# A change to a kernel

A Trainium2 kernel in raw Bass. Each change is traced through the code before it is run; then its result is given, and at the end why.

## The inputs

From the reference program:

~~~python
D_MODEL = 1024
BATCH = 1
SEQ = 256
DEPTH = 2
DEC_BATCH = 8
DEC_SEQ = 1
PAST_LEN = 256
PAGE_SIZE = 128
D_POOL = D_MODEL // 2
POOL_WINDOWS = (2, 4, 8, 16)
POOL_GROUP = D_POOL // len(POOL_WINDOWS)
POOL_HIST = max(POOL_WINDOWS) - 1
D_CONV = D_MODEL // 2
CONV_WIDTH = 3
HEAD_DIM = 64
N_HEADS = D_MODEL // HEAD_DIM
N_KV = 4
GROUP = N_HEADS // N_KV
D_ATTN = N_HEADS * HEAD_DIM
D_KV = N_KV * HEAD_DIM
ROT_DIM = HEAD_DIM // 4
ROPE_THETA = 500000.0
CMP_LEN = 32
CMP_STRIDE = 16
SEL_LEN = 64
N_SEL = 8
WINDOW = 512
Q_BLOCK = 64
FORCE_SCORE = 1.0e4
LN_EPS = 1e-5
ALPHA = (2 * DEPTH) ** 0.25
BETA = (8 * DEPTH) ** -0.25
IN_SIZES = (D_POOL, D_POOL,
            D_CONV, D_CONV, D_CONV, D_CONV,
            D_ATTN, D_KV, D_KV, D_KV, D_KV, D_KV, D_KV, 3 * N_HEADS, D_ATTN,
            3 * D_MODEL)
D_IN = sum(IN_SIZES)
kernel_name = 'nsa_pool_conv_gated_hybrid_step'
~~~

The reference program's inputs, by name, type and shape:

~~~text
x_prompt: float32 [1, 256, 1024]
x_sample: float32 [8, 1, 1024]
cache_k_cmp: float32 [2, 20, 128, 4, 64]
cache_v_cmp: float32 [2, 20, 128, 4, 64]
cache_k_sel: float32 [2, 20, 128, 4, 64]
cache_v_sel: float32 [2, 20, 128, 4, 64]
page_table: int32 [8, 2]
state_k_win: float32 [2, 8, 256, 4, 64]
state_v_win: float32 [2, 8, 256, 4, 64]
state_pool: float32 [2, 8, 15, 512]
state_conv: float32 [2, 8, 2, 512]
w_in: float32 [2, 1024, 9776]
pool_w: float32 [2, 4, 128, 128]
pool_scale: float32 [2, 512]
conv_w: float32 [2, 3, 512]
cmp_pe: float32 [2, 2, 32, 64]
cmp_w: float32 [2, 2, 2048, 64]
proj_a: float32 [2, 512, 1024]
proj_b: float32 [2, 512, 1024]
proj_c: float32 [2, 1024, 1024]
w_out: float32 [2, 1024, 1024]
ln_g: float32 [2, 1024]
ln_b: float32 [2, 1024]
~~~

## The kernel

This version passes the check below. Parts that the changes do not touch are left out, as marked.

~~~python
from contextlib import ExitStack
import numpy as np
import concourse.bass as bass
from concourse import mybir
F32 = mybir.dt.float32
F32R = mybir.dt.float32r
BF16 = mybir.dt.bfloat16
I32 = mybir.dt.int32
ALU = mybir.AluOpType
ACT = mybir.ActivationFunctionType
AX_X = mybir.AxisListType.X
P = 128
DEPTH = 2
D_MODEL = 1024
SEQ = 256
NB = 8
T = SEQ + NB
PAST = 256
KEYS = PAST + 1
HD = 64
HEADS = 16
PAIRS = HEADS // 2
GP = 2
R = 4
CT = 16
TAPS = 32
CMP_CACHED = NB * 2 * 4 * P // 2
CMP_OWN = 2 * 4 * SEQ // 2
NC = 15
KT8 = D_MODEL // P
ALPHA = (2 * DEPTH) ** 0.25
EPS = 1e-5
QK = HD ** -0.5
MASKED = -1.0e30
FLOOR = -1.0e29
WINDOWS = (2, 4, 8, 16)
HIST = 15
KC, VC, KS, KW, VS, VW, Q, NG = 0, 2, 4, 6, 8, 10, 12, 20
PU, CB, CC, CX, PZ, CZ, AZ = 21, 25, 29, 33, 37, 41, 45
KEPT = 53
LATE = 38
Y_A_HI, Y_B_HI, Y_C_HI, M_HI = VS, CZ, KC, AZ
LATE_PV = 46
ROPED = [KS, KS + 1, KW, KW + 1] + list(range(Q, Q + 8))
ROPE_PAIRS = [KS, KW] + list(range(Q, Q + 8, 2))
RING = 5
K_HI, Q_HI = 2, 6
WARM = 11
PRM = {}
_at = 0
for _name, _n in (("pool_scale", 4), ("conv_w", 12), ("ln_g", 8), ("ln_b", 8), ("pe_k", CT), ("pe_v", CT),
                  ("pool_hist", 4 * NB * HIST), ("conv_hist", 4 * 2 * NB), ("pool_w", 4 * P)):
    PRM[_name] = (_at, _n)
    _at += _n
N_PRM = _at
CST = {}
_at = 0
for _name, _n in (("rope_c", T), ("rope_s", T), ("cmp_c", CT), ("cmp_s", CT), ("ident", P), ("perm", P),
                  ("mask_pick", 2 * P), ("mask_rows", HD), ("cmp_mask", 2 * CT), ("own_row", NB), ("own_head", 4 * P),
                  ("inv_count", 4 * CT), ("gate_head", HEADS), ("gate_type", 3),
                  ("own_pick", GP * 2 * HD)):
    CST[_name] = (_at, _n)
    _at += _n
N_CST = _at
ST_PP, ST_PS, ST_CP, ST_CS, N_ST = 0, 60, 540, 548, 612
FIRST_TILES = [*range(KC, VS), *range(Q, NG + 1), *range(VS, Q), *range(NG + 1, 25)]
COMPRESS_STEPS = (
    {16: [("cmp_k", 0)], 18: [("cmp_sum", 0), ("cmp_v", 0)], 19: [("cmp_rope", 0)], 21: [("cmp_sum", 1)]},
    {10: [("cmp_k", 0)], 12: [("cmp_v", 0)], 13: [("cmp_sum", 0)], 16: [("cmp_rope", 0)], 18: [("cmp_sum", 1)]})
AFTER_PLACE = {
    8: [("cmp_swap", 0)], 9: [("rope", 0)], 10: [("cmp_swap", 1)], 11: [("rope", 1)], 13: [("rope", 2)],
    15: [("rope", 3)], 17: [("gate_in", 0), ("rope", 4)], 18: [("gates", 0)], 19: [("rope", 5)], 20: [("k_split", 0)],
    21: [("cmp_scores", 0)], 22: [("cmp_vrows", 0), ("q_split", 0), ("cmp_back", 0)],
    23: [("v_rows", 0), ("v_rows", 1), ("v_new_in", 0)], 24: [("cmp_soft", 0), ("v_new", 0)]}
AFTER_OUT = {1: [("shift", 0)], 3: [("square", 0), ("square", 1)], 4: [("square", 2), ("square", 3)],
             5: [("square", 4)], 6: [("square", 5)]}
def make_order(l):
    order = []
    for n, tile in enumerate(FIRST_TILES):
        order += [("dense", tile)] + AFTER_PLACE.get(n, [])
        order += COMPRESS_STEPS[l].get(n, [])
        if l and n in (2, 3):
            order.append(("pre_out", n - 2))
    nxt = 25
    for p in range(PAIRS):
        order.append(("scores", p))
        if p == 0:
            order.append(("cmp_sums", 0))
# ... lines 89 to 133 left out
POOL_AFTER = (2, 3, 4, 6, 7, 9, 10, 12)
CMP_PV_AFTER = (3, 5)
GATE_RING = 3
COPIES = 4
Y_PARTS = [(CB, Y_B_HI, 4), (PU, Y_A_HI, 4)] + [(Q + 2 * n, Y_C_HI + 2 * n, 2) for n in range(4)]
ORDERS = [make_order(l) for l in range(DEPTH)]
STEPS = [(l, step, i) for l in range(DEPTH) for step, i in ORDERS[l]]
_silu = [s for s in ORDERS[0] if s[0] == "silu" or s[0] == "dense" and s[1] >= AZ]
SIGMOIDS, SIGMOIDS_BEFORE = len(_silu), {s: n + 1 for n, s in enumerate(_silu)}
SLOTS_OF_STEP = {"dense": 1, "cmp_k": 1, "cmp_v": 1, "gate": 1, "merge": 2, "out": 1, "pre_k": 1, "pre_v": 1}
COMPRESS = ("cmp_k", "cmp_v", "pre_k", "pre_v")
SLOT_OF, SLOTS, SPLIT_SLOTS = {}, 0, []
# ... lines 146 to 151 left out
SPLIT_NO = {n: d for d, n in enumerate(SPLIT_SLOTS)}
SPLITS = len(SPLIT_SLOTS)
HI_RING = 3
D0, D1, SA, SB, PT0, PT1, OT, MI = range(8)
def banks_of(l, step, i):
    if step in ("pre_k", "pre_v"):
        return [] if i else [(PT0, PT1)[step == "pre_v"]]
    if l and step in ("cmp_k", "cmp_v"):
        return [(SB, PT0)[step == "cmp_v"]]
    if step == "dense":
        return [(FIRST_TILES.index(i) if i < len(FIRST_TILES) else i) % 2]
# ... lines 163 to 182 left out
    if step == "one_pv":
        return [OT] if i else []
    return {"v_new": [OT], "cmp_k": [SA, SB], "gates": [MI], "centre": [PT0, PT1, OT, MI],
            "cmp_v": [OT, PT0], "cmp_rope": [MI],
            "cmp_vrows": [SB], "cmp_scores": [SA], "cmp_back": [PT1], "cmp_turn": [PT0], "one_cmp_scores": [SB],
            "one_cmp_turn": [MI], "one_out": [MI]}.get(step, [])
def plan_fills():
    fill, total = {}, [0] * 8
    for l, step, i in STEPS:
        for j, b in enumerate(banks_of(l, step, i)):
            total[b] += 1
            fill[l, step, i, j] = (b, total[b])
    return fill
FILL = plan_fills()
BY_SLOT = set(SLOTS_OF_STEP)
def filled_count(l, step, i, j):
    bank, k = FILL[l, step, i, j]
    return bank, sum(1 for (_, s, _, _), (b, m) in FILL.items() if b == bank and m <= k and s not in BY_SLOT)
def plan_splits():
# ... lines 202 to 206 left out
    for l in range(DEPTH):
        for p in range(PAIRS):
            split[l, "scores", p] = split.pop((l, "dense", 25 + 2 * p))
        for n, tile in enumerate(FIRST_TILES):
            for step, i in COMPRESS_STEPS[l].get(n, []):
                if step in ("cmp_k", "cmp_v"):
                    split[l, step, i] = split.pop((l, "dense", FIRST_TILES[n + 1]))
        split[l, "norm", 0] = split[l, "out", KT8 - 1]
        split[l, "out", KT8 - 1], split[l, "out", KT8 - 2] = split[l, "out", KT8 - 2], []
    return split
SPLIT_AT = plan_splits()
SWAP_AFTER = {SLOT_OF[l, "dense", n + 1] + 1: (l, n) for l in range(DEPTH) for n in [KC, VC] + ROPE_PAIRS}
PARAMS_AT = {SLOT_OF[l, "dense", RING]: l for l in range(DEPTH)}
CROSS_AFTER = {SLOT_OF[l, step, 0] + l: (l, n) for l in range(DEPTH) for n, step in enumerate(("cmp_k", "cmp_v"))}
ROPE_Z = [0, 2, 0, 2, 4, 6]
VECTOR_STEPS = 100
def trunk(nc, x_in, weights, params, consts, pages, kcmp, vcmp, ksel, vsel, kwin, vwin,
          y_out, kv_out, state_out, kwin_out, vwin_out):
    n_pool = kcmp.shape[1]
    with ExitStack() as ctx:
        def sb(name, shape, dt=F32):
            return ctx.enter_context(nc.sbuf_tensor(name, shape, dt))
        def sem(name):
            return ctx.enter_context(nc.semaphore(name))
        bank = [ctx.enter_context(nc.psum_tensor(f"bank{b}", [P, 512], F32)) for b in range(8)]
        def shared(name, shape, at, dt=F32R):
            return nc.alloc_sbuf_tensor_at(name, shape, dt, offset=at)
# ... lines 234 to 248 left out
        cache_a = sb("cache_a", [P, 10 * GP * PAST])
        cache_b = sb("cache_b", [P, 10 * GP * PAST])
        prm = sb("prm", [P, N_PRM])
        cst = sb("cst", [P, N_CST])
        page = sb("page", [1, NB * 2], I32)
        mask_pick = sb("mask_pick", [P, 2, P], BF16)
        mask_rows = sb("mask_rows", [P, HD], BF16)
        ones = sb("ones", [P, P])
        less_ones = sb("less_ones", [P, P])
        eps = sb("eps", [P, 1])
        v_rows = sb("v_rows", [P, 2, 4 * P])
# ... lines 260 to 291 left out
        NE = HIST + SEQ
# ... lines 293 to 309 left out
        g = h[:, CC:CC + 3 * GATE_RING, :].rearrange("p (a j) t -> p a j t", j=3)
        probs_flat = probs[:, :, :].rearrange("p a n -> p (a n)")
        cs = mf[:, KT8 * T - 32 * CT:KT8 * T].rearrange("p (n c) -> p n c", c=CT)
        cs_t = probs_flat[:, 0:GP * SEQ]
        tap_view = [c[:, 0:CMP_CACHED].rearrange("p (n s m) -> p s n m", s=KT8, m=32) for c in (cache_a, cache_b)]
        own_rows = [c[:, CMP_CACHED:CMP_CACHED + CMP_OWN].rearrange("p (s u m) -> p s u m", s=KT8, u=2)
                    for c in (cache_a, cache_b)]
        p_one = probs_flat[:, 0:2 * KEYS].rearrange("p (a n) -> p a n", a=2)
        p_one_t = probs_t[:, :, :, :].rearrange("p a b n -> p (a b n)")[:, 0:4 * P].rearrange("p (a n) -> p a n", a=2)
        o_one = probs_flat[:, 768:768 + 2 * GP * P]
        cmp_view = [c[:, 0:CMP_CACHED].rearrange("p (s t) -> p s t", t=4 * HD) for c in (cache_a, cache_b)]
        k_one = cache_a[:, 0:NB * GP * KEYS].rearrange("p (b g t) -> p b g t", b=NB, g=GP)
        v_one = cache_b[:, 0:NB * 2 * 2 * P].rearrange("p (b t n) -> p b t n", b=NB, t=2)
        def c(name):
            at, n = CST[name]
            return cst[:, at:at + n]
        def pr(name, i=0, n=None):
            at, size = PRM[name]
            return prm[:, at + i:at + i + (size if n is None else n)]
        ident, perm = c("ident"), c("perm")
        consts_loaded, pages_loaded = sem("consts_loaded"), sem("pages_loaded")
        x_loaded = [sem(f"x_pair{k}_loaded") for k in range(KT8 // 2)]
        params_loaded = sem("params_loaded")
        landed = [sem(f"weight_landed{s}") for s in range(RING)]
        cmp_k_landed, cmp_v_landed = sem("cmp_k_landed"), sem("cmp_v_landed")
        sel_k_landed, sel_v_landed = sem("sel_k_landed"), sem("sel_v_landed")
        win_k_landed, win_v_landed = sem("win_k_landed"), sem("win_v_landed")
        slots_done = sem("slots_done")
        x_ready = sem("x_ready")
        x_hi_ready = sem("x_hi_ready")
        w_hi_ready, w_lo_ready = sem("w_hi_ready"), sem("w_lo_ready")
        second_hi_ready = sem("second_hi_ready")
        output_ready, last_ready, centered = sem("output_ready"), sem("last_ready"), sem("centered")
        scaled, residual = sem("scaled"), sem("residual")
        filled = [sem(f"bank{b}_filled") for b in range(8)]
        emptied = [sem(f"bank{b}_emptied") for b in range(8)]
        tables_ready = sem("tables_ready")
        ones_ready = sem("ones_ready")
        vector_step = sem("vector_step")
        roped = sem("roped")
        z_clear = sem("z_clear")
        rope_landed = [sem(f"rope_halves{u}_landed") for u in range(len(ROPE_PAIRS))]
        own_landed = [sem("own_k_halves_landed"), sem("own_v_halves_landed")]
        cmp_in_ready, cmp_swapped = sem("cmp_in_ready"), sem("cmp_swapped")
        other_landed = [sem("other_k_halves_landed"), sem("other_v_halves_landed")]
        v_new_ready = sem("v_new_ready")
        gate_d_ready = sem("gate_d_ready")
        cmp_out_ready = sem("cmp_out_ready")
        kc_ready, kc_summed = sem("kc_ready"), sem("kc_summed")
        cmp_shifted, cmp_exped, cmp_probs = sem("cmp_shifted"), sem("cmp_exped"), sem("cmp_probs")
        max_ready, probs_ready = sem("max_ready"), sem("probs_ready")
        early_odd, late_even = sem("early_odd_scores"), sem("late_even_scores")
        k_hi_ready, k_split = sem("k_hi_ready"), sem("k_split")
        q_hi_ready, q_split = sem("q_hi_ready"), sem("q_split")
        q_pad_clear, q_pad_ready = sem("q_pad_clear"), sem("q_pad_ready")
        k_new_ready = sem("k_new_ready")
        one_max_ready, one_exped, one_probs = sem("one_max_ready"), sem("one_exped"), sem("one_probs")
        sel_v_used = sem("sel_v_used")
        sigmoids = sem("sigmoids")
        pooled, convolved = sem("pooled"), sem("convolved")
        y_ready = sem("y_ready")
# ... lines 371 to 383 left out
        def wait_slot(eng, l, step, i, j=None):
            s = SLOT_OF[l, step, i] + (SLOTS_OF_STEP[step] - 1 if j is None else j)
            eng.wait_ge(slots_done, RING + s + 1)
        def wait_filled(eng, l, step, i, j=0):
            b, k = filled_count(l, step, i, j)
            eng.wait_ge(filled[b], k)
        def wait_emptied(eng, l, step, i, j=0):
            b, k = FILL[l, step, i, j]
            eng.wait_ge(emptied[b], k)
        @block.sync
        def _(sp):
            def load(row, i):
                return sp.dma_start(ring[:, i % RING, :, :], weights[row].rearrange("a p (k n) -> (a p) k n", k=KT8)
                                    ).then_inc(landed[i % RING], 16)
            def swap(l, first):
                for n in (first, first + 1):
                    wait_emptied(sp, l, "dense", n)
                if first in ROPE_PAIRS:
                    u = ROPE_PAIRS.index(first)
                    if u == 0:
                        sp.wait_ge(z_clear, 1)
                    if 2 <= u < 4:
                        sp.wait_ge(roped, l * len(ROPED) + 2 * (u - 1))
# ... lines 407 to 413 left out
                else:
                    if first == KC:
                        sp.wait_ge(z_clear, 1)
                    dst = 4 if first == KC else 6
                    for at in (0, HD):
                        sp.dma_start(z[HD - at:2 * HD - at, dst:dst + 2, 0:SEQ], h[at:at + HD, first:first + 2, 0:SEQ]
                                     ).then_inc(own_landed[first // VC], 16)
            def cross(l, which):
                for j in range(1 if l else 2):
                    wait_emptied(sp, l, ("cmp_k", "cmp_v")[which], 0, j)
                if l:
                    wait_emptied(sp, l - 1, ("pre_k", "pre_v")[which], 0)
                for at in (0, HD):
                    sp.dma_start(other[HD - at:2 * HD - at, which], halves[at:at + HD, which]
                                 ).then_inc(other_landed[which], 16)
# ... lines 429 to 433 left out
            for n in range(2, SLOTS):
# ... lines 435 to 442 left out
                if n in PARAMS_AT:
                    l = PARAMS_AT[n]
                    sp.wait_ge(x_ready, (l + 1) * (KT8 // 2))
                    sp.dma_start(prm[:, :], params[l]).then_inc(params_loaded, 16)
            for k in range(KT8 // 2):
                part = slice(2 * k, 2 * k + 2)
                if k < KT8 // 2 - 1:
                    sp.wait_ge(output_ready, k + 1)
                if k >= KT8 // 2 - 2:
                    sp.wait_ge(last_ready, k - KT8 // 2 + 3)
                sp.dma_start(y_out[:, part, :], m[:, part, :]).then_inc(y_stored, 16)
            sp.wait_ge(y_stored, KT8 // 2 * 16)
        @block.gpsimd
        def _(pool):
            pool.dma_start(page[:, :], pages).then_inc(pages_loaded, 16)
            pool.memset(ones[:, :], 1.0 / D_MODEL).then_inc(ones_ready, 1)
            pool.memset(eps[:, :], EPS)
            pool.memset(zf, 0.0).then_inc(z_clear, 1)
            for which in range(2):
                pool.memset(own_rows[which][:, :, 1, :], 0.0)
            for t in (kc_all, vc_all, kc_bd):
                dims = " ".join("abcd"[:len(t.shape) - 1])
                pool.memset(t[tuple(slice(None) for _ in t.shape)].rearrange(f"p {dims} -> p ({dims})"), 0.0)
            pool.memset(p_cmp[:, :], 0.0)
            pool.memset(less_ones[:, :], -1.0 / D_MODEL)
            pool.wait_ge(landed[RING - 1], 16)
            pool.dma_start(cst[:, :], consts).then_inc(consts_loaded, 16)
            pool.wait_ge(consts_loaded, 16)
            pool.tensor_copy(mask_pick[:, :, :], c("mask_pick").rearrange("p (a n) -> p a n", a=2))
            pool.tensor_copy(mask_rows[:, :], c("mask_rows")).then_inc(tables_ready, 1)
            pool.wait_ge(pages_loaded, 16)
            def load_pages(l, cache, dst_of, landed_sem):
                with pool.Fori(0, NB) as b:
                    for half in range(2):
                        pg = pool.value_load(page[0:1, bass.ds(b * 2 + half, 1)], min_val=0, max_val=n_pool - 1)
                        pool.dma_start(dst_of(b, half), cache[bass.ds(l, 1), bass.ds(pg, 1)].rearrange(
                            "a b p n -> (a b p) n" if len(cache.shape) == 4 else "a b p g n -> (a b p) g n")
                            ).then_inc(landed_sem, 16)
            def cmp_dst(view):
                return lambda b, half: view[:, bass.ds(b * 2 + half, 1), :].rearrange("p s t -> p (s t)")
            def go():
                pool.sem_inc(pool_goes, 1)
            for l in range(DEPTH):
                if l == 0:
                    pool.wait_ge(x_ready, KT8 // 2)
                    go()
                    load_pages(l, kcmp, cmp_dst(cmp_view[0]), cmp_k_landed)
                    load_pages(l, vcmp, cmp_dst(cmp_view[1]), cmp_v_landed)
                pool.wait_ge(roped, l * len(ROPED) + 4)
                go()
                pool.dma_start(kv_out[bass.ds(l, 1), :, 0:VS].rearrange("a p n t -> (a p) n t"), h[:, 0:VS, :]
                               ).then_inc(k_stored, 16)
                pool.wait_ge(max_ready, l * HEADS + 2)
                wait_slot(pool, l, "cmp_k", 0)
                go()
                load_pages(l, ksel, lambda b, half: k_one[:, bass.ds(b, 1), :, half * P:half * P + P].rearrange(
                    "p s g t -> p (s g) t"), sel_k_landed)
                for n in range(VS, Q):
                    wait_emptied(pool, l, "dense", n)
                go()
                pool.dma_start(kv_out[bass.ds(l, 1), :, VS:Q].rearrange("a p n t -> (a p) n t"), h[:, VS:Q, :]
                               ).then_inc(v_stored, 16)
                wait_slot(pool, l, "cmp_v", 0)
                go()
                load_pages(l, vsel, lambda b, half: v_one[:, bass.ds(b, 1), half, :].rearrange(
                    "p s n -> p (s n)"), sel_v_landed)
                pool.wait_ge(x_hi_ready, (l + 1) * (KT8 // 2))
                pool.wait_ge(roped, (l + 1) * len(ROPED))
                go()
                pool.memset(zf[:, 0:NB * GP * 32], 0.0).then_inc(q_pad_clear, 1)
                pool.wait_ge(q_pad_clear, l + 1)
                go()
                for g2 in range(2):
                    rows = slice(g2 * HD, g2 * HD + HD)
# ... lines 517 to 525 left out
                pool.wait_ge(state_ready, 2 * l + 1)
                go()
                pool.tensor_copy(state[:, ST_PP:ST_PS].rearrange("p (g t) -> p g t", g=4),
                                 pu_ext[:, :, SEQ:SEQ + HIST])
                pool.tensor_copy(state[:, ST_PS:ST_CP].rearrange("p (g b t) -> p g b t", g=4, b=NB),
                                 pu_one[:, :, :, 1:HIST + 1]).then_inc(state_staged, 1)
                for n in range(COPIES):
                    pool.wait_ge(max_ready, l * HEADS + HEADS - 2 * (COPIES - n) + 2)
                    go()
                    rows = slice(n * P // COPIES, (n + 1) * P // COPIES)
                    pool.dma_start(kwin_out[l, rows], kwin[l, rows]).then_inc(win_copied, 16)
                    pool.dma_start(vwin_out[l, rows], vwin[l, rows]).then_inc(win_copied, 16)
                wait_filled(pool, l, "one_scores", 0)
                go()
                pool.dma_start(k_one[:, :, :, 0:PAST].rearrange("p b g t -> p (b g) t"),
                               kwin[bass.ds(l, 1)].rearrange("a p n t -> (a p) n t")).then_inc(win_k_landed, 16)
                pool.wait_ge(state_ready, 2 * l + 2)
                go()
                pool.tensor_copy(state[:, ST_CP:ST_CS].rearrange("p (g t) -> p g t", g=4), hc_ext[:, :, SEQ:SEQ + 2])
                pool.tensor_copy(state[:, ST_CS:N_ST].rearrange("p (g j b) -> p g j b", g=4, j=2),
                                 hc_one[:, :, 1:3, :]).then_inc(state_staged, 1)
                pool.wait_ge(state_staged, 2 * l + 2)
                go()
                pool.dma_start(state_out[l], state[:, :]).then_inc(state_stored, 16)
                pool.wait_ge(sel_v_used, l + 1)
                go()
                pool.dma_start(v_one.rearrange("p b t n -> p (b t n)"),
                               vwin[bass.ds(l, 1)].rearrange("a p n -> (a p) n")).then_inc(win_v_landed, 16)
                if l + 1 < DEPTH:
                    wait_filled(pool, l, "one_scores", 1)
                    wait_emptied(pool, l, "merge", 0)
                    go()
                    load_pages(l + 1, kcmp, cmp_dst(cmp_view[0]), cmp_k_landed)
                    wait_filled(pool, l, "one_pv", 1)
                    go()
                    load_pages(l + 1, vcmp, cmp_dst(cmp_view[1]), cmp_v_landed)
                for i in range(1, KT8 - 1):
                    if i == 1:
                        pool.wait_ge(shifted, l + 1)
                    else:
                        wait_emptied(pool, l, "out", i)
                    go()
                    pool.tensor_tensor(z_sum, z_sum if i > 1 else z[:, 0, :], z[:, i, :], ALU.add).then_inc(z_summed, 1)
                    pool.wait_ge(squared, l * KT8 + i + 1)
                    go()
                    pool.tensor_tensor(h[:, 0, :], h[:, 0, :], h[:, i, :], ALU.add).then_inc(squares_summed, 1)
                    pool.wait_ge(z_summed, l * (KT8 - 2) + i)
                    pool.wait_ge(squares_summed, l * (KT8 - 2) + i)
            wait_emptied(pool, DEPTH - 1, "out", KT8 - 1)
            go()
            pool.tensor_tensor(z_all, z_sum, z[:, KT8 - 1, :], ALU.add).then_inc(all_summed, 1)
            pool.wait_ge(win_copied, 2 * COPIES * DEPTH * 16)
# ... lines 578 to 581 left out
        def _(pe):
            pe.sem_inc(slots_done, RING)
            def keep_warm(times, columns):
                for n in range(times):
                    pe.matmul(bank[OT][:, 0:columns], ones[:, :], c("rope_c")[:, 0:columns] if columns > P else ones[:, :],
                              start=True, stop=True)
            pe.wait_ge(ones_ready, 1)
            keep_warm(WARM, P)
            for l in range(DEPTH):
                def weight(i):
                    s = i % RING
                    pe.wait_ge(landed[s], (i // RING + 1) * 16)
                    return ring[:, s]
                def split_weight_at(i):
                    d = SPLIT_NO[i]
                    pe.wait_ge(w_lo_ready, d + 1)
                    return w_hi[:, d % HI_RING], w_lo[:, i % RING]
                def out_bank(step, i, j=0):
                    b, k = FILL[l, step, i, j]
                    if k > 1:
                        pe.wait_ge(emptied[b], k - 1)
                    return bank[b]
                def done(ins, step, i, j=0):
                    b, _ = FILL[l, step, i, j]
                    ins.then_inc(filled[b], 1)
                def product(out, w, rhs, k0=0, kn=KT8, ready=None):
                    w_high, w_rest = w
                    for k in range(kn):
                        if ready:
                            ready(k)
                        high, rest = rhs(k)
                        pe.matmul(out, w_high[:, k0 + k, :], high, start=(k == 0), stop=False)
                        pe.matmul(out, w_rest[:, k0 + k, :], high, start=False, stop=False)
                        ins = pe.matmul(out, w_high[:, k0 + k, :], rest, start=False, stop=(k == kn - 1))
                    return ins
                def own_scores(out, n, keys):
                    for q in range(2):
                        for gp in range(GP):
                            for b4 in range(4):
                                b = 4 * q + b4
                                ins = pe.matmul(out[32 * b4:32 * b4 + 32, 0:n], q_pad[:, b, gp, :], keys(b, gp),
                                                start=(q == 0 and gp == 0), stop=(q == 1 and gp == 1),
                                                skip_group_check=True)
                    return ins
                def cached_tap(out, w, which, tap):
                    return pe.matmul(out[:, 0:CMP_CACHED // KT8].rearrange("p (n m) -> p n m", m=32), w[:, tap, :],
                                     tap_view[which][:, tap], start=(tap == 0), stop=(tap == KT8 - 1))
                def x_tile(k):
                    return x_hi[:, k, :], x_lo[:, k, :]
                def first_tiles():
                    out, (w_high, w_rest) = out_bank("dense", 0)[:, 0:T], split_weight_at(SLOT_OF[0, "dense", 0])
                    for pair in range(KT8 // 2 + 1):
# ... lines 634 to 638 left out
                        if pair:
                            pe.wait_ge(x_ready, pair)
                            for k in (2 * pair - 2, 2 * pair - 1):
                                ins = pe.matmul(out, w_high[:, k, :], x_lo[:, k, :], start=False, stop=(k == KT8 - 1))
# ... lines 643 to 655 left out
                for step, i in ORDERS[l]:
                    if step == "dense":
# ... lines 658 to 660 left out
                        elif i == 0:
# ... lines 662 to 674 left out
                            for n in range(2):
                                for k in range(KT8):
                                    if n == 0 and k % 2 == 0:
                                        pe.wait_ge(x_ready, l * (KT8 // 2) + k // 2 + 1)
                                    ins = pe.matmul(outs[n], ws[n][0][:, k, :], x_lo[:, k, :], start=False,
                                                    stop=(k == KT8 - 1))
                                ins.then_inc(slots_done, 1)
                    elif step == "v_rows":
                        if l == 0 and i == 0:
                            pe.wait_ge(tables_ready, 1)
                        if i == 0:
                            for n in (VW, VW + 1):
                                wait_emptied(pe, l, "dense", n)
                        out = out_bank(step, i)
                        for n in range(4):
                            ins = pe.transpose(out[:, n * P:n * P + P], h[:, VS + n, i * P:i * P + P], ident)
                        done(ins, step, i)
                    elif step == "v_new":
                        out = out_bank(step, i)
                        pe.wait_ge(v_new_ready, l + 1)
                        for gp in range(GP):
                            ins = pe.transpose(out[0:2 * NB, gp * P:gp * P + P],
                                               v_new_c[:, gp, :, :].rearrange("p a b -> p (a b)"), ident)
                        done(ins, step, i)
                    elif step == "gates":
                        wait_emptied(pe, l, "dense", NG)
                        out = out_bank(step, i)
                        for qi in range(2):
                            pe.transpose(out[:, qi * P:qi * P + P], h[:, NG, (1 - qi) * P:(2 - qi) * P], ident)
                        pe.wait_ge(gate_d_ready, l + 1)
                        ins = pe.matmul(out[:, 2 * P:2 * P + 3], gate_d[0:48, :, :].rearrange("p a b -> p (a b)"),
                                        c("gate_type")[0:48, :], start=True, stop=True)
                        done(ins, step, i)
                    elif step in ("pre_k", "pre_v"):
                        which = int(step == "pre_v")
                        if i == 0:
                            pre_bank = out_bank(step, 0)
                            pe.wait_ge(cmp_v_landed if which else cmp_k_landed, (l + 2) * 16 * 2 * NB)
                            pre_w = weight(SLOT_OF[l, step, 0])
                        ins = cached_tap(pre_bank, pre_w, which, i)
                        if i == KT8 - 1:
                            ins.then_inc(slots_done, 1)
                    elif step in ("cmp_k", "cmp_v"):
                        which = int(step == "cmp_v")
                        outs = [out_bank(step, i, j) for j in range(1 if l else 2)]
                        if l == 0:
                            pe.wait_ge(cmp_v_landed if which else cmp_k_landed, 16 * 2 * NB)
                        pe.wait_ge(cmp_in_ready, 2 * l + 1 + which)
                        pe.wait_ge(cmp_swapped, 2 * l + 1 + which)
# ... lines 724 to 731 left out
                        ins.then_inc(slots_done, 1)
                    elif step == "cmp_rope":
                        out = out_bank(step, i)
                        pe.wait_ge(kc_summed, l + 1)
# ... lines 736 to 774 left out
                    elif step == "scores":
# ... lines 776 to 778 left out
                        def factors(rows, part):
                            q_high, k_high = z_r[rows, Q_HI + i % 2, :], z_r[rows, K_HI:K_HI + 4, :]
                            q_rest, k_rest = h_r[rows, tile, :], h_r[rows, KS:KS + 4, :]
                            return ((q_high, k_high), (q_rest, k_high), (q_high, k_rest))[part]
                        def late_scores(g2, br, part):
                            q_of, k_of = factors(slice(g2 * HD, g2 * HD + HD), part)
                            return pe.matmul(late[g2][:, br * 2 * P:(br + 1) * 2 * P], q_of[:, P:2 * P],
                                             k_of[:, 2 * br + gp, 0:2 * P], start=(br == 0 and part == 0), stop=False,
                                             skip_group_check=True)
                        def early_scores(g2, part):
                            q_of, k_of = factors(slice(g2 * HD, g2 * HD + HD), part)
                            return pe.matmul(early[:, g2 * 2 * P:(g2 + 1) * 2 * P].rearrange("p (a n) -> p a n", a=2),
                                             q_of[:, 0:P], k_of[:, gp:gp + 3:2, 0:P],
                                             start=(g2 == 1 and part == 0), stop=False, skip_group_check=True)
                        def masked(blocks, g2, half):
                            rows = slice(g2 * HD, g2 * HD + HD)
                            return pe.matmul(blocks[:, :, half * HD:half * HD + HD], mask_pick[rows, half, :],
                                             mask_rows[rows, :].unsqueeze(1).to_broadcast([HD, blocks.shape[1], HD]),
                                             start=False, stop=(half == 1), skip_group_check=True)
                        pe.wait_ge(k_split, l + 1)
# ... lines 799 to 943 left out
                        def merge_tile(k):
                            return h_r[:, M_HI + k, :], m_lo[:, k, :]
# ... lines 946 to 977 left out
                    elif step == "centre":
                        pe.wait_ge(all_summed, 1)
                        for j in range(4):
                            out = out_bank(step, i, j)[:, 0:T]
                            pe.matmul(out, ident, z[:, 4 + j, :], start=True, stop=False)
                            done(pe.matmul(out, less_ones[:, :], z_all, start=False, stop=True), step, i, j)
                    elif step == "mean":
                        pe.wait_ge(shift_ready, l + 1)
# ... lines 986 to 991 left out
        def _(act):
            def round_weight(slot, d):
                act.activation(w_hi[:, d % HI_RING], ring[:, slot % RING], ACT.Copy).then_inc(w_hi_ready, 1)
# ... lines 995 to 1003 left out
            for l in range(DEPTH):
                def emptied_by(ins, step, i, j=0):
                    ins.then_inc(emptied[FILL[l, step, i, j][0]], 1)
                def cached_out(layer, step, which):
                    b = FILL[layer, step, 0, 0][0]
                    src = bank[b][:, :].rearrange("p (b t g n) -> p t b g n", b=NB, t=2, g=4)
                    for t in range(2):
                        ins = act.activation(halves[:, which, 0:NB, :, 8 * t:8 * t + 8], src[:, t], ACT.Copy)
                    ins.then_inc(emptied[b], 1)
                def round_next(step, i, which=None):
                    for n, d in enumerate(SPLIT_AT.get((l, step, i), [])):
                        if which is not None and n != which:
                            continue
                        slot = SPLIT_SLOTS[d]
                        act.wait_ge(landed[slot % RING], (slot // RING + 1) * 16)
                        if d >= HI_RING:
                            act.wait_ge(slots_done, RING + SPLIT_SLOTS[d - HI_RING] + 1)
                        round_weight(slot, d)
                for step, i in ORDERS[l]:
# ... lines 1023 to 1052 left out
                    elif step == "pre_out":
                        wait_slot(act, l - 1, "pre_v" if i else "pre_k", 0)
                        cached_out(l - 1, "pre_v" if i else "pre_k", i)
                    elif step in ("cmp_k", "cmp_v"):
                        wait_slot(act, l, step, i)
                        which = int(step == "cmp_v")
                        if l == 0:
                            cached_out(l, step, which)
# ... lines 1061 to 1181 left out
        def _(dve):
            def rest_of_weight(slot, d):
                dve.tensor_tensor(w_lo[:, slot % RING], ring[:, slot % RING], w_hi[:, d % HI_RING].bitcast(F32),
                                  ALU.subtract).then_inc(w_lo_ready, 1)
            def rest_of_input(k):
                dve.tensor_tensor(x_lo[:, 2 * k:2 * k + 2, :], m[:, 2 * k:2 * k + 2, :],
                                  x_hi[:, 2 * k:2 * k + 2, :].bitcast(F32), ALU.subtract).then_inc(x_ready, 1)
            dve.wait_ge(w_hi_ready, 1)
            rest_of_weight(0, 0)
# ... lines 1191 to 1195 left out
            for l in range(DEPTH):
                steps = [0]
                def link(ins):
                    steps[0] += 1
                    ins.then_inc(vector_step, 1)
                    dve.wait_ge(vector_step, l * VECTOR_STEPS + steps[0])
                def emptied_by(ins, step, i, j=0):
                    ins.then_inc(emptied[FILL[l, step, i, j][0]], 1)
                    wait_emptied(dve, l, step, i, j)
                def rest_next(step, i, which=None):
                    for n, d in enumerate(SPLIT_AT.get((l, step, i), [])):
                        if which is not None and n != which:
                            continue
                        dve.wait_ge(w_hi_ready, d)
                        rest_of_weight(SPLIT_SLOTS[d], d)
                for step, i in ORDERS[l]:
                    if step not in ("scores", "merge", "norm"):
                        rest_next(step, i)
                    if step == "dense" and i >= AZ:
                        dve.wait_ge(sigmoids, l * SIGMOIDS + SIGMOIDS_BEFORE[step, i])
                        emptied_by(dve.tensor_tensor(h[:, i, :], h[:, i, :], bank[FILL[l, step, i, 0][0]][:, 0:T],
                                                     ALU.mult), step, i)
                    if step == "gate_in":
                        wait_emptied(dve, l, "dense", NG)
                        for q in range(2):
                            ins = dve.tensor_tensor(
                                gate_d[0:48, q:NB:2, :],
                                h[0:48, NG, SEQ + 4 * q:SEQ + 4 * q + 4].unsqueeze(2).to_broadcast([48, 4, HEADS]),
                                c("gate_head")[0:48, :].unsqueeze(1).to_broadcast([48, 4, HEADS]), ALU.mult)
                        ins.then_inc(gate_d_ready, 1)
                        dve.wait_ge(gate_d_ready, l + 1)
                    if step == "rope":
                        first, at = ROPE_PAIRS[i], ROPE_Z[i]
                        if l == 0 and i == 0:
                            dve.wait_ge(tables_ready, 1)
                        dve.wait_ge(rope_landed[i], (l + 1) * 4 * 16)
                        tiles, swapped = h[:, first:first + 2, :], z[:, at:at + 2, :]
                        dve.tensor_tensor(swapped, swapped, c("rope_s").unsqueeze(1).to_broadcast([P, 2, T]), ALU.mult)
                        link(dve.tensor_tensor(tiles, tiles, c("rope_c").unsqueeze(1).to_broadcast([P, 2, T]),
                                               ALU.mult))
                        dve.tensor_tensor(tiles, tiles, swapped, ALU.add).then_inc(roped, 2)
                        dve.wait_ge(roped, l * len(ROPED) + 2 * i + 2)
                    elif step == "v_new_in":
                        for n in (VW, VW + 1):
                            wait_emptied(dve, l, "dense", n)
                        dve.tensor_copy(v_new_c[:, :, :, :], h[:, VS:VS + 4, SEQ:T].rearrange(
                            "p (a g) b -> p g a b", a=2)).then_inc(v_new_ready, 1)
                        dve.wait_ge(v_new_ready, l + 1)
                    elif step == "v_new":
                        wait_filled(dve, l, step, i)
                        emptied_by(dve.tensor_copy(v_new[:, :], bank[OT][0:2 * NB, 0:2 * P]), step, i)
                    elif step == "gates":
                        wait_filled(dve, l, step, i)
                        link(dve.tensor_copy(gate[:, 0:96].rearrange("p (q n) -> p q n", q=2),
                                             bank[MI][:, 0:2 * P].rearrange("p (q n) -> p q n", q=2)[:, :, 0:48]))
                        emptied_by(dve.tensor_copy(gate[:, 96:99], bank[MI][:, 2 * P:2 * P + 3]), step, i)
                    elif step == "cmp_swap":
                        if i == 0:
                            dve.wait_ge(tables_ready, 1)
                            dve.wait_ge(params_loaded, (l + 1) * 16)
                        own = (cache_a, cache_b)[i][:, CMP_CACHED:CMP_CACHED + CMP_OWN].rearrange(
                            "p (s u g c) -> p u g c s", u=2, g=4, c=CT)
                        for n in range(2):
                            wait_emptied(dve, l, "dense", (KC, VC)[i] + n)
                        for j in range(2):
                            rows = slice(j * HD, j * HD + HD)
                            dve.tensor_copy(own[rows, 0, j::2, :, :], h[rows, (KC, VC)[i]:(KC, VC)[i] + 2, 0:SEQ].rearrange(
                                "p g (c j s) -> p j g c s", c=CT, j=2)[:, j])
                        dve.tensor_copy(own[:, 1, :, 0:2, :], pr(("pe_k", "pe_v")[i]).rearrange(
                            "p (c s) -> p c s", c=2).unsqueeze(1).to_broadcast([P, 4, 2, KT8])
                            ).then_inc(cmp_in_ready, 1)
                        dve.wait_ge(cmp_in_ready, 2 * l + 1 + i)
                    elif step == "cmp_sum":
                        dve.wait_ge(other_landed[i], (l + 1) * 2 * 16)
                        all_of = vc_all if i else kc_all
                        for g2 in range(2):
                            rows = slice(g2 * HD, g2 * HD + HD)
                            first, second = (other, halves) if g2 else (halves, other)
                            ins = dve.tensor_tensor(bias[rows, i:i + 1], first[rows, i, NB + 1, g2, 0:1],
                                                    second[rows, i, NB + 1, g2, 1:2], ALU.add)
                        link(ins)
# ... lines 1277 to 1287 left out
                        else:
# ... lines 1289 to 1291 left out
                            dve.wait_ge(cmp_out_ready, l + 1)
                    elif step == "cmp_rope":
                        wait_filled(dve, l, step, i)
                        flat = kc_all[:, :, :, :].rearrange("p g s c -> p (g s) c")
# ... lines 1296 to 1367 left out
                    elif step == "scale":
                        if i == HEADS // 2:
                            wait_slot(dve, l, "cmp_k", 0)
                            dve.tensor_copy(k_one[:, :, :, PAST], h[:, KS:KS + 2, SEQ:T].rearrange("p g b -> p b g")
                                            ).then_inc(k_new_ready, 1)
# ... lines 1373 to 1572 left out
                    elif step == "norm":
                        def center(first, n):
                            part = z[:, first:first + n, :]
                            dve.tensor_tensor(part, part, bank[SA][:, 0:T].unsqueeze(1).to_broadcast([P, n, T]),
                                              ALU.subtract).then_inc(centered, 1)
# ... lines 1578 to 1623 left out
                        for k in range(4):
                            dve.wait_ge(x_hi_ready, (l + 1) * 4 + k + 1)
                            for n in (2 * k, 2 * k + 1):
                                ins = dve.scalar_tensor_tensor(out=x_lo[:, n, :], in0=z[:, n, :],
                                                               scalar=pr("ln_b", n, 1),
                                                               in1=x_hi[:, n, :].bitcast(F32),
                                                               op0=ALU.add, op1=ALU.subtract)
                            ins.then_inc(x_ready, 1)
                        dve.wait_ge(x_ready, (l + 2) * 4)
                assert steps[0] == VECTOR_STEPS, f"VECTOR_STEPS is {steps[0]}"
def _constants():
# ... lines 1635 to 1655 left out
    row, col = q % HD, np.arange(HD)
    t["mask_rows"][:] = np.where((col[None, :] > row[:, None]) | (row[:, None] == HD - 1), MASKED, 0.0)
    below = row[:, None] < HD - 1
    t["mask_pick"][:, 0:P] = below & (q[None, :] == row[:, None])
    t["mask_pick"][:, P:2 * P] = np.where(q[None, :] < HD, ~below, below & (q[None, :] - HD == row[:, None]))
    end = np.arange(CT) * CT + TAPS - 1
    for qi in range(2):
# ... lines 1663 to 1679 left out
def kernel(**inputs):
# ... lines 1681 to 1683 left out
    D = DEPTH
    def tiles(w):
        _, kk, n = w.shape
        return w.reshape(D, kk // P, P, n // P, P).transpose(0, 3, 2, 1, 4).reshape(D, n // P, P, kk // P * P)
# ... lines 1688 to 1693 left out
    def part(name, n):
        return w_in[:, :, at[name]:at[name] + n]
    ng = np.zeros((D, D_MODEL, P), np.float32)
    ng[:, :, 0:48] = w_in[:, :, at["ng"] + (head[None, :] * 3 + np.arange(3)[:, None]).reshape(-1)]
    first = tiles(np.concatenate([part("kc", 256), part("vc", 256), part("ks", 256), part("kw", 256),
# ... lines 1699 to 1707 left out
    dense = np.concatenate([first, second], axis=1)
    rows = {"dense": lambda i: [dense[:, i]], "cmp_k": lambda i: [cmp[:, 0]],
            "cmp_v": lambda i: [cmp[:, 1]], "pre_k": lambda i: [cmp[:, 0]], "pre_v": lambda i: [cmp[:, 1]], "gate": lambda i: [mg[:, i % 3, i // 3]],
            "merge": lambda i: [ab[:, i], pc[:, i]], "out": lambda i: [out_w[:, i]]}
    weights = np.stack([row[l + (step in ("pre_k", "pre_v"))] for l, step, i in STEPS if (l, step, i) in SLOT_OF
                        for row in rows[step](i)], axis=0)
    def by_part(v, n):
        return v.reshape(D, n, P).transpose(0, 2, 1)
    pe = a["cmp_pe"].reshape(D, 2, 2, 2, KT8, HD).transpose(0, 1, 3, 5, 2, 4).reshape(D, 2, P, CT)
    params = np.concatenate([
# ... lines 1718 to 1722 left out
        a["pool_w"].transpose(0, 2, 1, 3).reshape(D, P, 4 * P)], axis=2)
    xs = np.concatenate([a["x_prompt"].reshape(SEQ, D_MODEL), a["x_sample"].reshape(NB, D_MODEL)], axis=0)
    pool_n = a["cache_k_cmp"].shape[1]
    def cache_cols(v):
        return v.reshape(D, pool_n, P, GP, P).transpose(0, 1, 4, 3, 2)
    def cache_chunks(v):
        return v.reshape(D, pool_n, KT8, 2, KT8, 4, HD).transpose(0, 1, 3, 6, 4, 5, 2).reshape(D, pool_n, P, 4 * HD)
    arrays = {
        "x_in": xs.T.reshape(KT8, P, T).transpose(1, 0, 2), "weights": weights, "params": params,
        "consts": _constants(), "pages": a["page_table"].reshape(1, -1).astype(np.int32),
        "kcmp": cache_chunks(a["cache_k_cmp"]), "vcmp": cache_chunks(a["cache_v_cmp"]),
        "ksel": cache_cols(a["cache_k_sel"]), "vsel": a["cache_v_sel"].reshape(D, pool_n, P, 4 * HD),
        "kwin": a["state_k_win"].reshape(D, NB, PAST, GP, P).transpose(0, 4, 1, 3, 2).reshape(D, P, NB * GP, PAST),
# ... lines 1736 to 1741 left out
    for name in arrays:
        arrays[name] = np.ascontiguousarray(arrays[name])
        args.append(nc.dram_tensor(name + "_dram", arrays[name].shape, mybir.dt.from_np(arrays[name].dtype),
                                   kind="ExternalInput").ap())
    for name, shape in outs.items():
        args.append(nc.dram_tensor(name + "_dram", shape, F32, kind="ExternalOutput").ap())
    trunk(nc, *args)
    got = _run(nc, [{name + "_dram": v for name, v in arrays.items()}], core_ids=[0]).results[0]
    got = {name: got[name + "_dram"] for name in outs}
    y = np.asarray(got["y"]).transpose(2, 1, 0).reshape(T, D_MODEL)
    kv = np.asarray(got["kv"]).reshape(D, P, 6, GP, T).transpose(2, 0, 4, 3, 1).reshape(6, D, T, 4, HD)
    kc, vc, ks, kw, vs, vw = (kv[n] for n in range(6))
    st = np.asarray(got["state"])
    def p_of(v):
        return v[:, 0:SEQ].reshape(D, 1, SEQ, 4, HD)
    def s_of(v):
        return v[:, SEQ:T].reshape(D, NB, 1, 4, HD)
# ... lines 1759 to 1764 left out
    s_conv = st[:, :, ST_CS:N_ST].reshape(D, P, 4, 2, NB).transpose(0, 4, 3, 2, 1).reshape(D, NB, 2, 512)
    out = (y[0:SEQ].reshape(1, SEQ, D_MODEL), y[SEQ:T].reshape(NB, 1, D_MODEL),
           p_of(kc), p_of(vc), p_of(ks), p_of(vs), p_of(kw), p_of(vw), p_pool, p_conv,
           s_of(kc), s_of(vc), s_of(ks), s_of(vs),
# ... lines 1769 to 1771 left out
~~~

## The check

Each version is built for the chip and then run in the instruction-level simulator with its race detector on. The run must end, and the outputs must be finite and agree with the reference within bounds. A version can fail by a data race, a semaphore race, a deadlock, NaN or inf, wrong values, a read of memory that it has not written, or a refusal by the build. The simulator fills memory that was never written with NaN and refuses most reads of bytes that still belong to an earlier tile. The race detector takes semaphore waits and drains, with what follows from them, as order. Queue order serves between TensorE's matmuls and transposes, except in the row-tile case below; on another engine it does not order a compute instruction's write after an earlier compute instruction's read, whatever the distance. It also counts as data races, when nothing orders them, two engines on one PSUM bank and 32-partition quadrant, reads included; two matmuls from different row tiles of one tiling mode into one bank and quadrant; and two Pool instructions in which different Q7 cores both read or both write the same 16 partitions, the cores being counted from each operand's start partition. A wait on an engine's compute instruction covers its earlier compute instructions. Most reads of SBUF or PSUM bytes last written under another tensor's name are refused, padding included.

## Change 1, to the kernel above

~~~diff
--- before.py
+++ after.py
@@ -62,10 +62,11 @@
     CST[_name] = (_at, _n)
     _at += _n
 N_CST = _at
+N_ROPE = 2 * T
 ST_PP, ST_PS, ST_CP, ST_CS, N_ST = 0, 60, 540, 548, 612
 FIRST_TILES = [*range(KC, VS), *range(Q, NG + 1), *range(VS, Q), *range(NG + 1, 25)]
 COMPRESS_STEPS = (
-    {16: [("cmp_k", 0)], 18: [("cmp_sum", 0), ("cmp_v", 0)], 19: [("cmp_rope", 0)], 21: [("cmp_sum", 1)]},
+    {15: [("cmp_k", 0)], 17: [("cmp_v", 0)], 18: [("cmp_sum", 0)], 19: [("cmp_rope", 0)], 21: [("cmp_sum", 1)]},
     {10: [("cmp_k", 0)], 12: [("cmp_v", 0)], 13: [("cmp_sum", 0)], 16: [("cmp_rope", 0)], 18: [("cmp_sum", 1)]})
 AFTER_PLACE = {
     8: [("cmp_swap", 0)], 9: [("rope", 0)], 10: [("cmp_swap", 1)], 11: [("rope", 1)], 13: [("rope", 2)],
@@ -327,7 +328,8 @@
             at, size = PRM[name]
             return prm[:, at + i:at + i + (size if n is None else n)]
         ident, perm = c("ident"), c("perm")
-        consts_loaded, pages_loaded = sem("consts_loaded"), sem("pages_loaded")
+        rope_tables_loaded, consts_loaded, pages_loaded = (
+            sem("rope_tables_loaded"), sem("consts_loaded"), sem("pages_loaded"))
         x_loaded = [sem(f"x_pair{k}_loaded") for k in range(KT8 // 2)]
         params_loaded = sem("params_loaded")
         landed = [sem(f"weight_landed{s}") for s in range(RING)]
@@ -466,10 +468,7 @@
             pool.memset(p_cmp[:, :], 0.0)
             pool.memset(less_ones[:, :], -1.0 / D_MODEL)
             pool.wait_ge(landed[RING - 1], 16)
-            pool.dma_start(cst[:, :], consts).then_inc(consts_loaded, 16)
-            pool.wait_ge(consts_loaded, 16)
-            pool.tensor_copy(mask_pick[:, :, :], c("mask_pick").rearrange("p (a n) -> p a n", a=2))
-            pool.tensor_copy(mask_rows[:, :], c("mask_rows")).then_inc(tables_ready, 1)
+            pool.dma_start(cst[:, 0:N_ROPE], consts[:, 0:N_ROPE]).then_inc(rope_tables_loaded, 16)
             pool.wait_ge(pages_loaded, 16)
             def load_pages(l, cache, dst_of, landed_sem):
                 with pool.Fori(0, NB) as b:
@@ -480,14 +479,16 @@
                             ).then_inc(landed_sem, 16)
             def cmp_dst(view):
                 return lambda b, half: view[:, bass.ds(b * 2 + half, 1), :].rearrange("p s t -> p (s t)")
+            pool.wait_ge(x_ready, KT8 // 2)
+            load_pages(0, kcmp, cmp_dst(cmp_view[0]), cmp_k_landed)
+            pool.dma_start(cst[:, N_ROPE:N_CST], consts[:, N_ROPE:N_CST]).then_inc(consts_loaded, 16)
+            load_pages(0, vcmp, cmp_dst(cmp_view[1]), cmp_v_landed)
+            pool.wait_ge(consts_loaded, 16)
+            pool.tensor_copy(mask_pick[:, :, :], c("mask_pick").rearrange("p (a n) -> p a n", a=2))
+            pool.tensor_copy(mask_rows[:, :], c("mask_rows")).then_inc(tables_ready, 1)
             def go():
                 pool.sem_inc(pool_goes, 1)
             for l in range(DEPTH):
-                if l == 0:
-                    pool.wait_ge(x_ready, KT8 // 2)
-                    go()
-                    load_pages(l, kcmp, cmp_dst(cmp_view[0]), cmp_k_landed)
-                    load_pages(l, vcmp, cmp_dst(cmp_view[1]), cmp_v_landed)
                 pool.wait_ge(roped, l * len(ROPED) + 4)
                 go()
                 pool.dma_start(kv_out[bass.ds(l, 1), :, 0:VS].rearrange("a p n t -> (a p) n t"), h[:, 0:VS, :]
@@ -697,6 +698,8 @@
                                                v_new_c[:, gp, :, :].rearrange("p a b -> p (a b)"), ident)
                         done(ins, step, i)
                     elif step == "gates":
+                        if l == 0:
+                            pe.wait_ge(consts_loaded, 16)
                         wait_emptied(pe, l, "dense", NG)
                         out = out_bank(step, i)
                         for qi in range(2):
@@ -1216,6 +1219,8 @@
                         emptied_by(dve.tensor_tensor(h[:, i, :], h[:, i, :], bank[FILL[l, step, i, 0][0]][:, 0:T],
                                                      ALU.mult), step, i)
                     if step == "gate_in":
+                        if l == 0:
+                            dve.wait_ge(consts_loaded, 16)
                         wait_emptied(dve, l, "dense", NG)
                         for q in range(2):
                             ins = dve.tensor_tensor(
@@ -1227,7 +1232,7 @@
                     if step == "rope":
                         first, at = ROPE_PAIRS[i], ROPE_Z[i]
                         if l == 0 and i == 0:
-                            dve.wait_ge(tables_ready, 1)
+                            dve.wait_ge(rope_tables_loaded, 16)
                         dve.wait_ge(rope_landed[i], (l + 1) * 4 * 16)
                         tiles, swapped = h[:, first:first + 2, :], z[:, at:at + 2, :]
                         dve.tensor_tensor(swapped, swapped, c("rope_s").unsqueeze(1).to_broadcast([P, 2, T]), ALU.mult)
@@ -1251,7 +1256,6 @@
                         emptied_by(dve.tensor_copy(gate[:, 96:99], bank[MI][:, 2 * P:2 * P + 3]), step, i)
                     elif step == "cmp_swap":
                         if i == 0:
-                            dve.wait_ge(tables_ready, 1)
                             dve.wait_ge(params_loaded, (l + 1) * 16)
                         own = (cache_a, cache_b)[i][:, CMP_CACHED:CMP_CACHED + CMP_OWN].rearrange(
                             "p (s u g c) -> p u g c s", u=2, g=4, c=CT)
~~~

### Trace

1. The hunks in order.
 - `N_ROPE = 2 * T` = 528, a column bound inside `cst`.
 - Layer 0 `COMPRESS_STEPS`: `cmp_k` moves from place 16 to 15 and `cmp_v` from 18 to 17; `cmp_sum` 0 now follows `cmp_v`.
 - New semaphore `rope_tables_loaded`.
 - Pool: the `consts` load and the two mask copies leave the prologue; a load of `cst[:, 0:528]` takes their place.
 - Pool: layer 0 `kcmp`/`vcmp` loads are hoisted, the remaining constants load sits between them, then the mask copies and `tables_ready`; one `go()` disappears.
 - PE `gates` and DVE `gate_in`: new waits on `consts_loaded`.
 - DVE `rope` 0 waits on `rope_tables_loaded` instead of `tables_ready`.
 - DVE `cmp_swap` 0 loses its wait on `tables_ready`.

2. The table split. `rope_c` is at column 0 and `rope_s` at 264, so both end at 528 = `N_ROPE`; `cmp_c` starts there. The two DMAs write disjoint columns of `cst`, and together cover it. Each DMA has its own semaphore and 16 increments, so no wait can be met by the wrong load.

3. Readers of the second part. `gate_head` is read at `gate_in` (place 17), after `dve.wait_ge(consts_loaded, 16)`. `ident` and `gate_type` are read at `gates` (place 18) after the PE wait. `cmp_rope` at 19 follows both on DVE and PE. `v_rows` at 23 still waits `tables_ready` on PE, which covers `mask_pick` and `mask_rows`. Printed readers are closed; readers of `cst` in left-out lines cannot be judged.

4. Readers of the rope part. DVE `rope` 0 at place 9 waits `rope_tables_loaded` >= 16 before multiplying by `c("rope_s")`. `keep_warm(WARM, P)` has `columns` = 128, not above 128, so it reads `ones`. Those bytes are in place.

5. Could Pool's new order deadlock? It waits on `landed[RING - 1]`, `pages_loaded`, then `x_ready` >= 4, which DVE reaches through `rest_of_input` with no visible Pool dependence beyond prologue work. Then come 16 page loads, the constants, 16 more, and the wait on `consts_loaded`, a DMA issued just before. PE at place 15 needs `cmp_k_landed` = 256, issued before that wait. No printed line closes a cycle.

6. The moved compress steps. Place 15 holds tile Q+7 and place 16 NG. `plan_splits` now pops the splits of `FIRST_TILES[16]` and `FIRST_TILES[18]`, valid indices. The slot of Q+7 plus 1 is now the slot of `cmp_k`, so `SWAP_AFTER` and `CROSS_AFTER` hold the same key. They are separate dictionaries; how the SP loop handles both is in left-out lines. `FILL` recounts the banks, and `cmp_sum` 0 at 18 still waits `other_landed[0]` >= 32. Nothing printed breaks.

7. The missing `go()`. It only increments `pool_goes`; no printed wait names that semaphore. The printed lines cannot settle any count on it.

8. The removed wait in `cmp_swap`. Its table operand is `pr("pe_k")`, in `prm`, covered by `params_loaded`. So as a guard for constants the wait was unneeded. Question: did it order anything else? `tables_ready` was incremented by a late Pool `tensor_copy`, and a wait on it covers Pool's earlier compute instructions, including:
 `pool.memset(own_rows[which][:, :, 1, :], 0.0)`.

9. Bytes of that memset. `own_rows[0]` is `cache_a` from `CMP_CACHED` = 4096 for `CMP_OWN` = 1024 columns, viewed as s = 8, u = 2, m = 64. The memset writes, for each s, columns 4096 + 128s + 64 to 4096 + 128s + 127, on all partitions.

10. Bytes of the DVE write. `own` is the same 1024 columns as `(s u g c)` with g = 4, c = 16, so m = 16g + c. The line
 `dve.tensor_copy(own[:, 1, :, 0:2, :], pr(...))`
 writes u = 1, c = 0 and 1: for s = 0, g = 0 columns 4160 and 4161; for s = 7, g = 3 columns 5104 and 5105. All lie inside the memset's range, on the same partitions. The row copies above it use u = 0 and do not overlap. So two engines write the same bytes.

11. Is the pair still ordered by another path in layer 0? `cmp_swap` 0 runs at place 8, before `rope` 0 at place 9, so the new `rope_tables_loaded` wait is too late for it. Its waits are:
 - `params_loaded` >= 16: the SP DMA was issued after `x_ready`, a DVE increment.
 - `emptied` for tiles KC and KC+1: matmul evacuation, whose PE side waited `ones_ready`, incremented by the first memset and before the own-row memset.
 - `cmp_in_ready`: its own increment.
 `z_clear`, waited on by SP's swap, is incremented by the `zf` memset, also just before the own-row memsets, so it covers neither.

12. Indirect paths. PE meets a later Pool event at `cmp_k` (place 15, `cmp_k_landed`), too late. DVE's `gate_in` wait is at place 17, also too late. Pool's wait on `x_ready` precedes only its page loads and orders DVE before Pool, after the memset was issued. The Trainium skill's overview says engines run in parallel and synchronise only through semaphores, so the memset being early in Pool's queue gives no order against DVE. The left-out DVE lines 1191 to 1195 and first_tiles might hold a wait, but no printed Pool increment lies between the own-row memsets and the rope DMA.

13. Consequence. The write of the positional rows into u = 1 and the zeroing are unordered; a late memset would also erase the rows. `cmp_swap` 1 does the same in `cache_b`, after `rope` 0. It needs no decision, since `cmp_swap` 0 comes first.

14. Weighing. The split tables, the moved steps and Pool's order close on printed lines, save the left-out ones named. The removed wait carried an order for the own-row memset that the diff does not replace. The forecast is a data race in SBUF between Pool's memset of `own_rows[0]` and DVE's `cmp_swap` 0 write. In simulated time the memset probably finishes long before, so values would look right, but the detector needs semaphore order.

Verdict before the run: it fails with a data race (chance of passing: 9 in 100).

### Result

The version failed with a data race.

~~~text
RaceCondition: Single-core race (core 0)
WRITE(cache_a) without proper synchronization with prior op WRITE(cache_a) which is Pool instruction #9, but this WRITE is only synchronized with Pool instructions through #8.
Prior Instruction I-607 :  PL Memset out=[dt.float32@cache_a_set+4160:[[5120, 128], [128, 8], [1, 64]]] mode=Const constant=0 
Current Instruction I-9773 : DVE TensorCopy out=[dt.float32@cache_a_set+4160:[[5120, 128], [16, 4], [1, 2], [128, 8]]] in=[dt.float32@prm_set+32:[[1120, 128], [0, 4], [1, 16]]]  update:S[cmp_in_ready]++1
~~~

## Trying a fix

Steps 8 to 13 found it. Pool #9, I-607, is the `own_rows[0]` memset from column 4160; I-9773 is `cmp_swap` 0's positional write there. DVE's order stops at #8, the `zf` memset. The deleted `tables_ready` wait set it off; a semaphore on a later Pool memset must replace it.

~~~diff
--- before.py
+++ after.py
@@ -347,4 +347,5 @@
         emptied = [sem(f"bank{b}_emptied") for b in range(8)]
         tables_ready = sem("tables_ready")
+        clears_done = sem("clears_done")
         ones_ready = sem("ones_ready")
         vector_step = sem("vector_step")
@@ -467,5 +468,5 @@
                 pool.memset(t[tuple(slice(None) for _ in t.shape)].rearrange(f"p {dims} -> p ({dims})"), 0.0)
             pool.memset(p_cmp[:, :], 0.0)
-            pool.memset(less_ones[:, :], -1.0 / D_MODEL)
+            pool.memset(less_ones[:, :], -1.0 / D_MODEL).then_inc(clears_done, 1)
             pool.wait_ge(landed[RING - 1], 16)
             pool.dma_start(cst[:, 0:N_ROPE], consts[:, 0:N_ROPE]).then_inc(rope_tables_loaded, 16)
@@ -1257,4 +1258,5 @@
                     elif step == "cmp_swap":
                         if i == 0:
+                            dve.wait_ge(clears_done, 1)
                             dve.wait_ge(params_loaded, (l + 1) * 16)
                         own = (cache_a, cache_b)[i][:, CMP_CACHED:CMP_CACHED + CMP_OWN].rearrange(
~~~

The increment sits on the last prologue memset, so DVE's wait covers both `own_rows` memsets and those of `kc_all`, `vc_all`, `kc_bd` and `p_cmp`. Pool reaches it before any wait, so it adds no cycle. It costs one semaphore. What remains is a left-out reader of the later constants, a left-out count on `pool_goes`, or a fault in the moved `cmp_k` and `cmp_v`. These weigh less than the closed race. Chance of passing: 77 in 100.

The patched version passed the check.

The pass confirms that the race is gone and that the forecast's left-out risks stayed quiet in the check; the patched version was not run on a chip. The patch cures the fault and keeps the change. It orders more than the reported race needs: DVE also waits for the `kc_all`, `vc_all`, `kc_bd`, `p_cmp` and `less_ones` memsets, though the deleted wait covered those too. Whether a wait on the `own_rows` memsets alone would pass was not run. No other printed place needs mending.

## Why change 1 failed

By the check's rule a wait on an engine's compute instruction covers its earlier compute instructions, and queue position on Pool orders nothing against DVE. Before the change, the late `tensor_copy` behind `tables_ready` carried that order for every prologue memset. The Trainium skill's overview calls unsynchronised concurrent access a real hazard: a late memset would zero the positional rows. The memset is issued very early, so whether a chip run would be hit is open (not run).

The trace in hindsight. The forecast before the run was right. Steps 8 to 12 decided it: the deleted wait, the overlapping bytes, and the other waits that stop before the own-row memsets. The end of step 10's range recounts: 4096 + 896 + 64 + 48 = 5104.

One slip, step 2: "both end at 528". `rope_c` ends at 264; `rope_s` ends at 528. Its conclusion stands. Step 12's "precedes only its page loads" is loose as well: the `x_ready` wait also stands before the second constants load and the mask copies, which does not change its point.

Steps 3, 6, 7 and 12 touched left-out lines. Step 14's "the memset probably finishes long before" is a guess (not run). The failing run settles step 12's doubt: no left-out wait covered the memset before the first write. The patched version settles, for the check, the table split, the moved steps and the missing `go()`.

To carry over. When a change removes a semaphore wait because its named data is no longer needed, list the earlier instructions of the incrementing engine that the wait also covered, and find other order, direct or through another engine, for each that conflicts with a later access by the check's rules, such as the same bytes, with at least one of the two a write.
